# A change to a kernel

A Trainium2 kernel in Tile. Each change is traced through the code before it is run; then its result is given, and at the end why.

## The inputs

From the reference program:

~~~python
D_MODEL = 1024
BATCH = 1
SEQ = 512
DEPTH = 2
GRID_W = 64
CTX_LEN = 256
HEAD_DIM = 64
GROUP_WIDTH = D_MODEL // 4
D_MIX = 4 * GROUP_WIDTH
BLOCK = 128
WINDOW = 128
A_HEADS = GROUP_WIDTH // HEAD_DIM
A_KV = A_HEADS // 2
B_HEADS = GROUP_WIDTH // HEAD_DIM
B_KV = B_HEADS // 2
C_HEADS = GROUP_WIDTH // HEAD_DIM
C_DK = HEAD_DIM
C_DV = HEAD_DIM
C_CHUNK = 128
M_HEADS = GROUP_WIDTH // HEAD_DIM
M_HEADDIM = HEAD_DIM
M_GROUPS = 2
M_DSTATE = 128
M_CONV = 3
M_CHUNK = 128
M_WIDTH = M_HEADS * M_HEADDIM
CONV_CH = M_WIDTH + 2 * M_GROUPS * M_DSTATE
D_FF = 4 * D_MODEL
ROPE_BASE = 10000.0
EPS = 1e-6
SPLIT_SIZES = (
    A_HEADS * HEAD_DIM, A_KV * HEAD_DIM, A_KV * HEAD_DIM,
    B_HEADS * HEAD_DIM, B_KV * HEAD_DIM, B_KV * HEAD_DIM,
    C_HEADS * C_DK, C_HEADS * C_DK, C_HEADS * C_DV, C_HEADS * C_DV,
    4 * C_HEADS,
    M_WIDTH, M_WIDTH, M_GROUPS * M_DSTATE, M_GROUPS * M_DSTATE,
    2 * M_HEADS,
)
N_IN = int(sum(SPLIT_SIZES))
~~~

The reference program's inputs, by name, type and shape:

~~~text
x: float32 [1, 512, 1024]
c: float32 [1, 1024]
ctx: float32 [1, 256, 1024]
c_ctx: float32 [1024]
w_ada: float32 [2, 1024, 6144]
b_ada: float32 [2, 6144]
g_norm1: float32 [2, 1024]
g_norm2: float32 [2, 1024]
w_in: float32 [2, 1024, 3096]
sink_a: float32 [2, 4]
g_q_b: float32 [2, 64]
g_k_b: float32 [2, 64]
b_igate: float32 [2, 2, 4]
b_fgate: float32 [2, 2, 4]
g_mlstm: float32 [2, 256]
conv_w: float32 [2, 3, 768]
conv_b: float32 [2, 768]
a_log: float32 [2, 2, 4]
dt_bias: float32 [2, 2, 4]
d_skip: float32 [2, 4]
g_ssm: float32 [2, 256]
w_out: float32 [2, 1024, 1024]
w_ff1: float32 [2, 1024, 4096]
w_ff2: float32 [2, 4096, 1024]
g_final: float32 [1024]
~~~

## The kernel

This version passes the check below. Parts that the changes do not touch are left out, as marked.

~~~python
from contextlib import ExitStack
import concourse.bass as bass
import concourse.tile as tile
from concourse import mybir
from concourse._compat import with_exitstack
F32 = mybir.dt.float32
F32R = mybir.dt.float32r
I32 = mybir.dt.int32
BF16 = mybir.dt.bfloat16
AF = mybir.ActivationFunctionType
ALU = mybir.AluOpType
AX = mybir.AxisListType
PSUM = bass.MemoryType.PSUM
DRAM = bass.MemoryType.DRAM
P = 128
NL = 512
NX = 256
NT = NX + NL
NJ = NT // P
DEPTH = 2
EPS = 1e-6
BIG = 1e30
C_BADA, C_G1, C_G2, C_CW, C_CB, C_GM, C_GS, C_GB, C_GF = 0, 48, 56, 64, 82, 88, 90, 92, 94
NPC = 102
R_SINK, R_GATE, R_ALOG, R_DSK = 0, 4, 28, 36
NPR = 40
K_ID, K_LE, K_GE, K_HI, K_CV = 0, 128, 256, 384, 386
# ... lines 28 to 35 stand in the diff
    nc = tc.nc
    V, S, G, TE, SY = nc.vector, nc.scalar, nc.gpsimd, nc.tensor, nc.sync
    sb = ctx.enter_context(tc.tile_pool(name="sb", bufs=1))
    ps = ctx.enter_context(tc.tile_pool(name="ps", bufs=1, space=PSUM))
    dr = ctx.enter_context(tc.tile_pool(name="dr", bufs=1, space=DRAM))
    cnt = [0]
    def T(shape, dt=F32, tag=None, bufs=1, name=None):
        cnt[0] += 1
        nm = f"{name or tag}_{cnt[0]}"
        return sb.tile(list(shape), dt, tag=tag or nm, bufs=bufs, name=nm)
    slots = [0]
    def k6(role, shape, dt=F32, name="k6"):
        return T(shape, dt, f"k6_{slots[0][role]}", 1, name)
    def k3(shape, dt=F32R, name="k3"):
        return T(shape, dt, "k3", 16, name)
    def k4(shape, dt=F32, name="k4"):
        return T(shape, dt, "k4", 4, name)
    def ta(shape, dt=F32, name="ta"):
        return T(shape, dt, "ta", 5, name)
    def tf(shape, dt=F32, name="tf"):
        return T(shape, dt, "tf", 3, name)
    def th_(shape, dt=F32, name="th"):
        return T(shape, dt, "th", 4, name)
    def sm(shape, tag, dt=F32, bufs=1):
        return T(shape, dt, "s_" + tag, bufs, tag)
    def pt(shape, tag, bufs):
        cnt[0] += 1
        return ps.tile(list(shape), F32, tag=tag, bufs=bufs, name=f"{tag}_{cnt[0]}")
    def bulk(shape=(P, 512)):
        return pt(shape, "bulk", 2)
    def mx(shape=(P, 512)):
# ... lines 67 to 74 stand in the diff
            kw["bias"] = bias
        if accum is not None:
            kw["accum_out"] = accum
        return S.activation(o, i, f, scale=scale, **kw)
    def tt(o, a, b, op):
        return V.tensor_tensor(o, a, b, op)
    def ts(o, a, s1, s2_, op0, op1=None):
        if op1 is None:
            return V.tensor_scalar(o, a, s1, None, op0)
# ... lines 84 to 92 stand in the diff
    def bc(ap, shape, axis=-1):
        return ap.unsqueeze(len(ap.shape) if axis == -1 else axis).to_broadcast(list(shape))
    cs = T((P, NCST), name="cst")
    cc = sm((P, 8, 2), "cc")
# ... lines 97 to 105 stand in the diff
    mkn = T((P, P), BF16, name="mkn")
    pcs, prs, mods = [], [], []
    for l in range(DEPTH):
        pcs.append(T((P, NPC), name="pcol"))
        prs.append(T((P, NPR), name="prow"))
        mods.append(T((P, 2, 48), name="mod"))
# ... lines 112 to 115 left out
    act(sth, cc, AF.Tanh, scale=0.5)
    ts(sil, cc, 0.5, None, ALU.mult)
    stt(sil, sth, 1.0, sil, ALU.add, ALU.mult)
    silr = sm((P, 8, 4), "silr", F32R)
    V.tensor_copy(silr[:, :, 0:2], sil)
    tt(silr[:, :, 2:4], sil, silr[:, :, 0:2].bitcast(F32), ALU.subtract)
    sil2 = sm((P, 8, 4), "sil2")
    V.memset(sil2, 0.0)
    V.tensor_copy(sil2[:, :, 0:2], sil)
    V.tensor_copy(idb, ident)
# ... lines 126 to 142 stand in the diff
        v = sm((P, 24), "rv", bufs=2)[:, 0:n]
        y = sm((P, 24), "ry", bufs=2)[:, 0:n]
        w = sm((P, 24), "rw", bufs=2)[:, 0:n]
        ts(v, src, scale, eps, ALU.mult, ALU.add)
        ts(y.bitcast(I32), v.bitcast(I32), -0.5, float(0x5F3759DF), ALU.mult, ALU.add)
        for it in range(3):
            tt(w, y, y, ALU.mult)
            stt(w, w, -0.5, v, ALU.mult, ALU.mult)
# ... lines 151 to 157 stand in the diff
    raw_roles = [0, 1, 2, 4, 5, 6, 7, 8]
    def ada_first(i, cb):
        pt_ = s2()
        o, oc = pt_[0:4, 0, 0:256], pt_[:, 1, 0:4].rearrange("p (m v) -> p m v", v=2)
# ... lines 162 to 168 stand in the diff
            else:
                raw = k6(raw_roles[(2 * i + kh) % 8], (P, 4, 256), name="adaw")
                SY.dma_start(raw, wada[0, cb, kh])
                raws = [raw]
                rk = [raw[:, k, :] for k in range(4)]
            if mode == "D":
# ... lines 175 to 191 stand in the diff
            mm(oc[:, m, :], row[:, m * P:(m + 1) * P], cs[0:4, K_CV:K_CV + 2])
        tt(mods[0][:, :, 2 * cb:2 * cb + 2], oc.rearrange("p m v -> p v m"),
           pcs[0][:, C_BADA + 2 * cb:C_BADA + 2 * cb + 2].unsqueeze(1).to_broadcast([P, 2, 2]), ALU.add)
    ada_jobs = [(0, cb, (0, 1)) for cb in range(8, 24)]
    ada_jobs += [(1, cb, (0, 1) if cb < 8 else (0,)) for cb in range(24)]
    ada_state = {"i": 0, "pend": []}
    def ada_finish(keep=0):
        while len(ada_state["pend"]) > keep:
            l, cb, vs, accs = ada_state["pend"].pop(0)
# ... lines 201 to 207 stand in the diff
        i = ada_state["i"]
        ada_finish(keep)
        if i >= len(ada_jobs):
            return
        l, cb, vs = ada_jobs[i]
        with ExitStack() as st:
# ... lines 214 to 228 stand in the diff
                        if k > 0:
                            G.tensor_tensor(accs[vi], accs[vi], dst, ALU.add)
        ada_state["pend"].append((l, cb, vs, accs))
        ada_state["i"] = i + 1
    def feat(W, m, acts, sl):
        o = bulk((P, sl.stop - sl.start))
        ms = slice(m * P, (m + 1) * P)
        n = len(W)
        for k in range(n):
            h, lo = W[k]
            ah, al = acts[k]
            mm(o, h[:, ms], ah[:, sl], k == 0, False)
            mm(o, h[:, ms], al[:, sl], False, False)
            mm(o, lo[:, ms], ah[:, sl], False, k == n - 1)
        return o
    def tok_group(W, j, acts, n):
        o = bulk((P, n))
        js = slice(j * P, (j + 1) * P)
        for k in range(8):
            h, lo = W[k]
            ah, al = acts[k]
            mm(o, ah[:, js], h, k == 0, False)
            mm(o, ah[:, js], lo, False, False)
            mm(o, al[:, js], h, False, k == 7)
        return o
# ... lines 254 to 278 stand in the diff
        return s
    def norm_chunk(xv, sl, s, sh, row, h, lo, pool=False):
        t = ta((P, sl.stop - sl.start), name="xn")
        stt(t, xv, s, row, ALU.mult, ALU.mult)
        if pool:
            act(t, t, AF.Identity, bias=sh)
            act(h[:, sl], t, AF.Copy)
            G.tensor_tensor(lo[:, sl], t, h[:, sl].bitcast(F32), ALU.subtract)
            return
        act(h[:, sl], t, AF.Identity, bias=sh)
        stt(lo[:, sl], t, sh, h[:, sl].bitcast(F32), ALU.add, ALU.subtract)
    class Stream:
        def __init__(self):
            self.gen, self.credit, self.total = None, 0.0, 0.0
        def start(self, granules, total):
            assert self.gen is None
            self.gen, self.credit, self.total = self._run(granules), 0.0, total
        def _run(self, granules):
            nxt = granules[0][0]()
            for i, (_, groups) in enumerate(granules):
                W, nxt = nxt, None
                for gi, g in enumerate(groups):
                    if gi == PREF and i + 1 < len(granules):
                        nxt = granules[i + 1][0]()
                    yield from g(W)
                if nxt is None and i + 1 < len(granules):
# ... lines 305 to 310 stand in the diff
                except StopIteration:
                    self.gen = None
            if self.gen is None:
                self.credit = 0.0
        def flush(self):
            self.fill(1e9)
    stream = Stream()
    fill = stream.fill
    def g_feat(m, acts, sl, evac):
        def run(W):
            n = sl.stop - sl.start
            o = bulk((P, n))
            ms = slice(m * P, (m + 1) * P)
# ... lines 324 to 349 left out
    def g_do(f, t=0.05):
        def run(W):
            f()
            yield t
        return run
    xspill = dr.tile([P, 8, NL], F32, name="xspill")
    for l in range(DEPTH):
        slots[0] = MAPS[l]
        need = l < DEPTH - 1
        pc_, pr_, md = pcs[l], prs[l], mods[l]
# ... lines 360 to 378 stand in the diff
                s = norm_scale(l, v, C_G1, 8)
                for c in range(8):
                    norm_chunk(xr[c // 2][:, c % 2, sl], sl, s[:, c:c + 1], md[:, v, c:c + 1], row, *hs[c], pool=True)
# ... lines 382 to 390 stand in the diff
        def rotate(pp, g, a, rp):
            qs = tf((P, NL), name="qs")
            for b in range(4):
# ... lines 394 to 403 left out
        def put_q(src, eo, sl):
            E, O = eo[:, 0, sl], eo[:, 1, sl]
# ... lines 406 to 425 left out
        def attend_s(a, kv, j):
# ... lines 427 to 490 left out
            R = th_((P, P), name="R")
            V.tensor_copy(R.rearrange("p (e v) -> p e v", e=2), bc(den, (P, 2, 64)))
            return a, kv, j, blocks, Ps, R
        def attend_v(st, yt, mid, f):
# ... lines 495 to 524 left out
            tm = th_((P, P), name="tm")
            act(tm[0:64], pv[64:128, 0:P], AF.Copy)
            act(tm[64:128], pv[0:64, P:256], AF.Copy)
# ... lines 528 to 534 stand in the diff
            cur = [attend_s(a, *units[0])]
            fill(first)
            for i, (kv, j) in enumerate(units):
                st = cur[0]
                def mid():
                    if i + 1 < len(units):
# ... lines 541 to 546 stand in the diff
        VS = {a: k6(r, (P, 2, NJ, P), F32R, name="VS") for a, r in (("A", 4), ("B", 5))}
        for j in first_tok:
            o = tok_group(W, j, hs, 256)
# ... lines 550 to 553 left out
        W = granule(G_ABK, 0)
        khl["A"] = [k6(r, (P, 2, NT), F32R, name="KHL") for r in (6, 7)]
        pl = feat(W, 0, hs, LAT)
        put_k(rotate(pl, None, tf((P, NL), name="ra"), rp), khl["A"], LAT)
        put_k(feat(W, 0, hs, CTX), khl["A"], CTX)
        W = granule(G_AQ)
# ... lines 560 to 579 left out
        def gates():
# ... lines 581 to 599 left out
            ts(X[:, :, 0:8], u[:, :, 0:8], -1.0, None, ALU.mult)
            stt(X[:, :, 8:16], u[:, :, 8:16], -1.0, an.unsqueeze(1).to_broadcast([P, NJ, 8]), ALU.mult, ALU.mult)
            yield
# ... lines 603 to 609 stand in the diff
            tt(aS, GT[:, :, 0:8], cum[:, :, 0:8], ALU.subtract)
            R = th_((P, P), name="R")
            G.memset(R, 0.0)
            for d in range(2):
                V.tensor_copy(R[:, d * 32:d * 32 + 24].rearrange("p (j h) -> p j h", h=4), aS[:, :, d::2])
                V.tensor_copy(R[:, 64 + d * 32:88 + d * 32].rearrange("p (j h) -> p j h", h=4), cum[:, :, 8 + d::2])
            yield
            rt = bulk((P, P))
# ... lines 618 to 625 stand in the diff
            mm(me_ps[:, 24:48], RS[:, 0:1].to_broadcast([P, P]), cs[:, K_ID + 32:K_ID + 56])
            ME = sm((P, NJ, 8), "ME")
            for d in range(2):
# ... lines 629 to 672 left out
        t_lat, t_ctx, t_tok = 5.12, 2.56, 2.56
# ... lines 674 to 678 left out
            def run(o):
                if zs_[0] is None:
                    zs_[0] = k6(1, (P, NJ, 256), name="zs")
                tt(GT[:, j, :], o[:, 0:24], pr_[:, R_GATE:R_GATE + 24], ALU.add)
                if j in out_tok:
                    th = tf((P, 256), name="thz")
                    act(th, o[:, 24:280], AF.Tanh, scale=0.5)
                    stt(zs_[0][:, j, :], th, 1.0, o[:, 24:280], ALU.add, ALU.mult)
            return run
        def ev_conv(i, m, sl):
            def run(pp):
# ... lines 690 to 694 left out
                stt(uu[:, 1:n], pp[:, 0:n - 1], cwh[:, c:c + 1], uu[:, 1:n], ALU.mult, ALU.add)
                stt(uu[:, 0:n - 1], pp[:, 1:n], cwh[:, 12 + c:13 + c], uu[:, 0:n - 1], ALU.mult, ALU.add)
                th = tf((P, n), name="thd")
# ... lines 698 to 704 stand in the diff
            for m in range(2):
                for sl in ([LAT, CTX] if need or i < 2 else [LAT]):
                    gs.append(g_feat(m, hs, sl, ev_conv(i, m, sl)))
# ... lines 708 to 716 stand in the diff
        stream.flush()
        for _ in gsteps:
            pass
# ... lines 720 to 722 left out
        def ev_v(j):
            def run(o):
                if "v1" not in kv_t:
                    kv_t["v1"] = k6(0, (P, NJ, 4, 65), name="v1")
                    G.memset(kv_t["v1"][:, :, :, 64:65], 1.0)
                act(kv_t["v1"][:, j, :, 0:64], o.rearrange("p (h v) -> p h v", v=64), AF.Copy)
            return run
        def ev_c(name, role, m, sl, scale):
            def run(o):
                if name not in kv_t:
                    kv_t[name] = k6(role, (P, 2, NT), name=name)
                act(kv_t[name][:, m, sl], o, AF.Copy, scale=scale)
            return run
        grs = [(lambda: granule(G_CV), [g_tok(j, hs, 256, ev_v(j)) for j in first_tok] + [astep]),
               (lambda: granule(G_CK), [g_feat(m, hs, sl, ev_c("kT", 2, m, sl, 1.0)) for m in range(2) for sl in (LAT, CTX)] + [astep]),
# ... lines 738 to 743 stand in the diff
        for j in range(NJ):
            for src, dst, e in ((fX, xtok, 0), (fB, btok, 1)):
                xp = mx((P, 256))
# ... lines 747 to 756 left out
        for st in range(5):
# ... lines 758 to 780 left out
        raws = [d_raw(out_tok[0])]
# ... lines 782 to 821 left out
        yD = k6(4, (P, 2, NT), name="yD")
        for j in out_tok:
            js = slice(j * P, (j + 1) * P)
            ts(zs[:, j, :], zs[:, j, :], ssD[:, j:j + 1], None, ALU.mult)
            yp = mx((P, 256))
            for m in range(2):
# ... lines 828 to 835 stand in the diff
        kB = k6(1, (P, NT), name="kB")
        qB = k6(7, (P, 2, NT), name="qB")
        rp = load_rope()
        def ev_o(j):
            return lambda o: act(tho[:, j, :], o, AF.Tanh, scale=0.5)
        def norm_b(dst, sl, g, sqs):
            def run(pp):
                sq = tf((P, sl.stop - sl.start), name="bsq")
                act(sq, pp, AF.Square)
                if sl is LAT:
                    rotate(pp, g, dst, rp)
                else:
                    act(dst, pp, AF.Copy, scale=g)
                sqs.append(sq)
            return run
        def rms_b(sl, sqs, use):
            def run():
                sq = sqs.pop()
                nj = (sl.stop - sl.start) // P
                kc = bulk((P, nj, 2))
                for i in range(nj):
                    mm(kc[:, i, :], sq[:, i * P:(i + 1) * P], cs[:, K_HI:K_HI + 2])
                kr = sm((P, 8), "kr", bufs=2)[:, 0:2 * nj]
                rsq(kr, kc.rearrange("p j h -> p (j h)"), 1.0 / 64.0, EPS)
                use(kr, nj)
            return run
        def use_k(sl):
            def run(kr, nj):
                R = tf((P, nj, P), name="kR")
                V.tensor_copy(R.rearrange("p j (h v) -> p (j h) v", v=64), bc(kr, (P, 2 * nj, 64)))
                kRs.append(R)
            return run
        def apply_k(sl):
            def run():
                R = kRs.pop()
                n = sl.stop - sl.start
                kw = bulk((P, n))
                for i in range(n // P):
                    TE.transpose(kw[:, i * P:(i + 1) * P], R[:, i, :], ident)
                tt(kB[:, sl], kB[:, sl], kw, ALU.mult)
            return run
        def use_q(m, sl):
            def run(kr, nj):
                j0 = sl.start // P
                ts(rq[:, j0:j0 + nj, 2 * m:2 * m + 2], kr.rearrange("p (j h) -> p j h", h=2), 0.125, None, ALU.mult)
            return run
        kRs, sqk, sqq = [], [], []
        grs = [(lambda: granule(G_CO), [g_tok(j, hs, 256, ev_o(j)) for j in out_tok] + [astep])]
# ... lines 884 to 891 left out
        for sl in (CTX, LAT):
            gs.append(g_do(rms_b(sl, sqk, use_k(sl)), 0.5))
            gs.append(g_do(apply_k(sl), 0.5))
# ... lines 895 to 900 stand in the diff
            kp = mx((P, 256))
            for m in range(2):
                TE.transpose(kp[:, m * P:(m + 1) * P], kT[:, m, j * P:(j + 1) * P], ident)
# ... lines 904 to 908 left out
        for st in range(5):
# ... lines 910 to 934 left out
        for ji, j in enumerate(out_tok):
# ... lines 936 to 952 left out
            fill(2 * fC_)
            num = s2()
            for e in range(2):
# ... lines 956 to 983 stand in the diff
            yn = tho[:, j, :].rearrange("p (h v) -> p h v", v=64)
            G.tensor_tensor(yn, yn, bc(ssC[:, 4 * j:4 * j + 4], (P, 4, 64)), ALU.mult)
            yp = mx((P, 256))
            for m in range(2):
# ... lines 988 to 996 stand in the diff
            put_k(kB[:, sl], khl["B"], sl)
        for m in range(2):
# ... lines 999 to 1093 stand in the diff
        def ffn2(b, at):
            sls = segs_out if need else (HALVES if b == 7 else [LAT])
            def part(W, cb, sl):
                for m in range(2):
                    n = sl.stop - sl.start
                    pp = bulk() if n == NL or b == 7 else mx((P, n))
                    pp = pp[:, 0:n]
                    ms = slice(m * P, (m + 1) * P)
                    for k in range(4):
                        h, lo = W[k]
# ... lines 1104 to 1130 left out
    for sl in HALVES:
        row = rms_row(lambda c: xr[c // 2][:, c % 2, sl], 256)
# ... lines 1133 to 1138 left out
def _arrange(inputs):
# ... lines 1140 to 1142 left out
    def feat(t):
        return t.T.reshape(8, 128, -1).transpose(1, 0, 2)
    r["xin"] = np.concatenate([feat(a["ctx"][0]), feat(a["x"][0])], axis=2)
    r["cin"] = np.stack([a["c"][0].reshape(8, 128).T, a["c_ctx"].reshape(8, 128).T], axis=2)
    def blocks(w, n):
        d, k, m = w.shape
        return w.reshape(d, k // 512, 4, 128, m // n, n).transpose(0, 4, 1, 3, 2, 5)
# ... lines 1150 to 1152 left out
        for part in range(2):
# ... lines 1154 to 1158 left out
    def run(start, n):
        return np.arange(start, start + n)
# ... lines 1161 to 1163 left out
    eqf = np.concatenate([run(64 * h, 64) for h in eq])
    gates = [2048 + (2 * d + p) * 4 + h for p in range(2) for h in eq for d in range(2)] + hd(3088)
    w = a["w_in"]
    c0 = np.concatenate([np.array(gates), run(2320, 256)])
    r["win0"] = w[:, :, c0].reshape(-1, 8, 128, 280).transpose(0, 2, 1, 3)
    order = [run(1024, 256), run(1280, 256), 1792 + eqf, run(2064, 256), run(2576, 256), run(2832, 256),
# ... lines 1170 to 1176 stand in the diff
    def cols(v):
        return v.reshape(-1, 128).T
    pc, pr = [], []
    for l in range(depth):
# ... lines 1181 to 1204 left out
def kernel(**inputs):
# ... lines 1206 to 1210 left out
    arrays, args = {}, []
    for name in _INS:
        v = laid[name]
        arrays[f"in_{name}_dram"] = v
# ... lines 1215 to 1221 stand in the diff
    return _np.ascontiguousarray(got.transpose(2, 1, 0)).reshape(1, 512, 1024)
~~~

## The check

Each version is built for the chip and then run in the instruction-level simulator with its race detector on. The run must end, and the outputs must be finite and agree with the reference within bounds. A version can fail by a data race, a semaphore race, a deadlock, NaN or inf, wrong values, a read of memory that it has not written, or a refusal by the build. The simulator fills memory that was never written with NaN and refuses most reads of bytes that still belong to an earlier tile. Tile gives a tile its slot at its first write; tiles of one tag take their slots in the order in which the code first writes them, while other ready work may be reordered; a deadlock over slots is found when the kernel is built. The race detector takes semaphore waits and drains, with what follows from them, as order. Queue order serves between TensorE's matmuls and transposes, except in the row-tile case below; on another engine it does not order a compute instruction's write after an earlier compute instruction's read, whatever the distance. It also counts as data races, when nothing orders them, two engines on one PSUM bank and 32-partition quadrant, reads included; two matmuls from different row tiles of one tiling mode into one bank and quadrant; and two Pool instructions in which different Q7 cores both read or both write the same 16 partitions, the cores being counted from each operand's start partition. A wait on an engine's compute instruction covers its earlier compute instructions. Most reads of SBUF or PSUM bytes last written under another tensor's name are refused, padding included.

## Change 1, to the kernel above

~~~diff
--- before.py
+++ after.py
@@ -28,8 +28,24 @@
 NCST = 388
 G_CQ, G_CK, G_CO, G_DX, G_DB, G_DC, G_CV, G_AQ, G_ABK, G_BQ, G_ABV = range(11)
 ADA_FIRST = "PD"
-MAN = 0
 PREF = 1
+FC = (3.0, 1.5, 3.0, 4.0)
+ADAN = 16
+ADAACT = (range(8), ())
+NACC = 4
+NADAP = 2
+NWH = 6
+NWR = 4
+ADAW = 1
+NADAR = 2
+LAGS = (None, None, None, None)
+WIN0 = "V"
+WIN1 = "V"
+WA0 = "V"
+WF0 = "V"
+WF1 = "V"
+XPOS = 0
+NPOOL = 2
 ORDERS = ([0, 1, 2, 3, 4, 5], [1, 0, 5, 4, 3, 2])
 @with_exitstack
 def tile_hybrid_backbone(ctx, tc, xin, cin, wada, win0, win, wout, wf1, wf2, pcol, prow, cst, rope, out, dbg=None, stop=None):
@@ -67,8 +83,11 @@
         return pt(shape, "mx", 2)
     def s2():
         return pt((P, 2, 512), "s2", 2)
+    last_mm, marks, lag = [None], [], [None]
     def mm(o, l, r, start=True, stop=True):
-        return TE.matmul(o, lhsT=l, rhs=r, start=start, stop=stop)
+        i = TE.matmul(o, lhsT=l, rhs=r, start=start, stop=stop)
+        last_mm[0] = i.ins
+        return i
     def act(o, i, f, bias=None, scale=1.0, accum=None):
         kw = {}
         if bias is not None:
@@ -84,9 +103,6 @@
         return V.tensor_scalar(o, a, s1, s2_, op0, op1)
     def stt(o, a, s, b, op0, op1):
         return V.scalar_tensor_tensor(o, a, s, b, op0, op1)
-    def dump(name, ap):
-        if dbg is not None and name in dbg:
-            SY.dma_start(dbg[name], ap)
     def mark(name):
         if dbg is not None and hasattr(dbg, "mark"):
             dbg.mark(name)
@@ -97,9 +113,9 @@
     SY.dma_start(cc, cin)
     SY.dma_start(cs, cst)
     ident = cs[:, K_ID:K_ID + P]
-    ones = T((P, P), name="ones")
+    ones = T((P, 1), name="ones")
     G.memset(ones, 1.0)
-    zer = T((P, P), name="zer")
+    zer = T((P, 1), name="zer")
     G.memset(zer, 0.0)
     idb = T((P, P), BF16, name="idb")
     mkp = T((P, P), BF16, name="mkp")
@@ -126,17 +142,24 @@
     ts(mkp, cs[:, K_LE:K_LE + P], BIG, -BIG, ALU.mult, ALU.add)
     ts(mkn, cs[:, K_GE:K_GE + P], BIG, -BIG, ALU.mult, ALU.add)
     last_dma = [None]
+    wphase, WMODE = ["in"], {}
     def wload(srcs):
         res = []
-        for src in srcs:
+        for si, src in enumerate(srcs):
             _, nk, n = src.shape
-            raw = T((P, nk, n), F32, "wraw", 2)
-            last_dma[0] = SY.dma_start(raw, src).ins
-            h = T((P, nk, n), F32R, "wh", 3)
-            lo = T((P, nk, n), F32R, "wl", 3)
-            act(h, raw, AF.Copy)
-            tt(lo, raw, h.bitcast(F32), ALU.subtract)
-            res += [(h[:, k, :], lo[:, k, :]) for k in range(nk)]
+            mode = WMODE[wphase[0]]
+            mode = mode[si % len(mode)]
+            step = 2 if n <= 256 else 1
+            for k in range(0, nk, 2):
+                h = T((P, 2, n), F32R, "wh", NWH)
+                lo = T((P, 2, n), F32R, "wl", NWH)
+                for q in range(0, 2, step):
+                    raw = T((P, step, n), F32, "wraw", NWR)
+                    last_dma[0] = SY.dma_start(raw, src[:, k + q:k + q + step, :]).ins
+                    hv, lv = h[:, q:q + step], lo[:, q:q + step]
+                    act(hv, raw, AF.Copy)
+                    (V if mode == "V" else G).tensor_tensor(lv, raw, hv.bitcast(F32), ALU.subtract)
+                res += [(h[:, q, :], lo[:, q, :]) for q in range(2)]
         return res
     def rsq(out_, src, scale, eps):
         n = src.shape[1]
@@ -151,7 +174,7 @@
             stt(out_ if it == 2 else y, w, 1.5, y, ALU.add, ALU.mult)
     LAT = slice(NX, NT)
     CTX = slice(0, NX)
-    MAPS = (tuple(range(12)), (2, 6, 10, 3, 8, 7, 1, 5, 9, 4, 0, 11))
+    MAPS = (tuple(range(12)), (7, 1, 5, 3, 9, 2, 6, 10, 8, 4, 0, 11))
     XIN_ROLES, XOUT_ROLES = (3, 9, 10, 11), (3, 4, 0, 11)
     slots[0] = MAPS[0]
     xr = [k6(r, (P, 2, NT), name="x") for r in XIN_ROLES]
@@ -162,7 +185,7 @@
         for kh in range(2):
             mode = ADA_FIRST[(2 * i + kh) % len(ADA_FIRST)]
             if i == 7:
-                raws = [T((P, 2, 256), F32, "adar", 2) for _ in range(2)]
+                raws = [T((P, 2, 256), F32, "wraw", NWR) for _ in range(2)]
                 for q in range(2):
                     SY.dma_start(raws[q], wada[0, cb, kh][:, 2 * q:2 * q + 2, :])
                 rk = [raws[k // 2][:, k % 2, :] for k in range(4)]
@@ -175,17 +198,16 @@
                 for k in range(4):
                     mm(o, sil2[:, 4 * kh + k, :], rk[k], kh == 0 and k == 0, kh == 1 and k == 3)
                 continue
-            h = T((P, 4, 256), F32R, "wh", 3)
-            lo = T((P, 4, 256), F32R, "wl", 3)
             E_ = G if mode == "P" else V
-            for q, raw in enumerate(raws):
-                w = 4 // len(raws)
-                qs_ = slice(q * w, q * w + w)
-                act(h[:, qs_], raw, AF.Copy)
-                E_.tensor_tensor(lo[:, qs_], raw, h[:, qs_].bitcast(F32), ALU.subtract)
-            for k in range(4):
-                mm(o, silr[:, 4 * kh + k, :], h[:, k, :], kh == 0 and k == 0, False)
-                mm(o, silr[:, 4 * kh + k, :], lo[:, k, :], False, kh == 1 and k == 3)
+            for k in range(0, 4, 2):
+                h = T((P, 2, 256), F32R, "wh", NWH)
+                lo = T((P, 2, 256), F32R, "wl", NWH)
+                w = raws[k // 2] if i == 7 else raws[0][:, k:k + 2]
+                act(h, w, AF.Copy)
+                E_.tensor_tensor(lo, w, h.bitcast(F32), ALU.subtract)
+                for q in range(2):
+                    mm(o, silr[:, 4 * kh + k + q, :], h[:, q, :], kh == 0 and k + q == 0, False)
+                    mm(o, silr[:, 4 * kh + k + q, :], lo[:, q, :], False, kh == 1 and k + q == 3)
         row = tf((4, 256), name="adarow")
         act(row, o, AF.Copy)
         for m in range(2):
@@ -201,7 +223,7 @@
             ap_ = bulk((P, 2, 2))
             for vi, v in enumerate(vs):
                 for m in range(2):
-                    mm(ap_[:, vi, m:m + 1], accs[vi][:, m * P:(m + 1) * P], ones[:, 0:1])
+                    mm(ap_[:, vi, m:m + 1], accs[vi][:, m * P:(m + 1) * P], ones)
             for vi, v in enumerate(vs):
                 tt(mods[l][:, v, 2 * cb:2 * cb + 2], ap_[:, vi, :], pcs[l][:, C_BADA + 2 * cb:C_BADA + 2 * cb + 2], ALU.add)
     def ada_step(keep=1, gate=None):
@@ -214,15 +236,15 @@
             st.enter_context(tc.high_priority(offset=-1000000))
             if gate is not None:
                 st.enter_context(tc.issue_after(gate))
-            accs = [sm((P, 256), "acc", bufs=4) for _ in vs]
-            for k2 in range(4):
-                w = T((P, 2, 256), F32, "adar", 2)
-                SY.dma_start(w, wada[l, cb, k2 // 2][:, (k2 % 2) * 2:(k2 % 2) * 2 + 2, :])
+            accs = [sm((P, 256), "acc", bufs=NACC) for _ in vs]
+            for k2 in range(8 // ADAW):
+                w = T((P, ADAW, 256), F32, "adar", NADAR)
+                SY.dma_start(w, wada[l, cb, k2 * ADAW // 4][:, (k2 * ADAW) % 4:(k2 * ADAW) % 4 + ADAW, :])
                 for vi, v in enumerate(vs):
-                    for kk in range(2):
-                        k = 2 * k2 + kk
-                        dst = accs[vi] if k == 0 else T((P, 256), F32, "adap", 2)
-                        if l == 0:
+                    for kk in range(ADAW):
+                        k = ADAW * k2 + kk
+                        dst = accs[vi] if k == 0 else T((P, 256), F32, "adap", NADAP)
+                        if k % 8 in ADAACT[l]:
                             act(dst, w[:, kk, :], AF.Copy, scale=sil[:, k, v:v + 1])
                         else:
                             G.tensor_tensor(dst, w[:, kk, :], sil[:, k, v:v + 1].to_broadcast([P, 256]), ALU.mult)
@@ -254,25 +276,32 @@
     def split_act(src, h, lo, sl):
         act(h[:, sl], src, AF.Copy)
         tt(lo[:, sl], src, h[:, sl].bitcast(F32), ALU.subtract)
+    class Rms:
+        def __init__(self, n, E=None):
+            self.n, self.E, self.acc = n, E or V, None
+        def add(self, x):
+            q = tf((P, self.n), name="sq")
+            act(q, x, AF.Square)
+            if self.acc is None:
+                self.acc = q
+            else:
+                self.E.tensor_tensor(self.acc, self.acc, q, ALU.add)
+        def row(self):
+            nj = self.n // P
+            col = mx((P, nj))
+            for i in range(nj):
+                mm(col[:, i:i + 1], self.acc[:, i * P:(i + 1) * P], ones)
+            r = sm((P, 4), "rc", bufs=2)
+            rsq(r[:, 0:nj], col, 1.0 / 1024.0, EPS)
+            row = mx((P, self.n))
+            for i in range(nj):
+                mm(row[:, i * P:(i + 1) * P], r[:, i:i + 1].to_broadcast([P, P]), ident)
+            return row
     def rms_row(xv, n):
-        nj = n // P
-        acc = tf((P, n), name="ssq")
+        st = Rms(n)
         for c in range(8):
-            if c == 0:
-                act(acc, xv(c), AF.Square)
-            else:
-                q = tf((P, n), name="sq")
-                act(q, xv(c), AF.Square)
-                tt(acc, acc, q, ALU.add)
-        col = mx((P, nj))
-        for i in range(nj):
-            mm(col[:, i:i + 1], acc[:, i * P:(i + 1) * P], ones[:, 0:1])
-        r = sm((P, 4), "rc", bufs=2)
-        rsq(r[:, 0:nj], col, 1.0 / 1024.0, EPS)
-        row = mx((P, n))
-        for i in range(nj):
-            mm(row[:, i * P:(i + 1) * P], r[:, i:i + 1].to_broadcast([P, P]), ident)
-        return row
+            st.add(xv(c))
+        return st.row()
     def norm_scale(l, v, g0, sc0, cs_=slice(0, 8)):
         s = sm((P, 8), "sc", bufs=4)
         stt(s[:, cs_], mods[l][:, v, sc0 + cs_.start:sc0 + cs_.stop], 1.0, pcs[l][:, g0 + cs_.start:g0 + cs_.stop], ALU.add, ALU.mult)
@@ -305,6 +334,17 @@
                     nxt = granules[i + 1][0]()
         def fill(self, t):
             self.credit += t
+            self.total -= t
+            if lag[0] is None or t > 1e8:
+                return self._emit()
+            marks.append(last_mm[0])
+            if len(marks) <= lag[0]:
+                return self._emit()
+            keep = last_mm[0]
+            with tc.issue_after(marks[-1 - lag[0]]):
+                self._emit()
+            last_mm[0] = keep
+        def _emit(self):
             while self.credit > 0 and self.gen is not None:
                 try:
                     self.credit -= next(self.gen)
@@ -360,19 +400,32 @@
         first_tok = [2, 3, 4, 5, 0, 1]
         out_tok = first_tok if need else list(range(2, 6))
         segs_out = [LAT, CTX] if need else [LAT]
+        WMODE = {"in": (WIN0, WIN1)[l], "a": (WA0, WIN1)[l], "f": (WF0, WF1)[l]}
+        wphase[0] = "in"
         mark(f"L{l}norm1")
         hs = [(k3((P, NT), name="h"), k3((P, NT), name="hl")) for _ in range(8)]
         if l == 0:
+            def start_x():
+                for q in range(4):
+                    SY.dma_start(xr[q], xin[:, 2 * q:2 * q + 2, :])
+                for sl in (LAT, CTX):
+                    row = rms_row(lambda c: xr[c // 2][:, c % 2, sl], sl.stop - sl.start)
+                    for c in range(8):
+                        xv = xr[c // 2][:, c % 2, sl]
+                        tt(xv, xv, row, ALU.mult)
             for q in range(4):
-                SY.dma_start(xr[q], xin[:, 2 * q:2 * q + 2, :])
-            rows = {v: rms_row(lambda c, sl=sl: xr[c // 2][:, c % 2, sl], sl.stop - sl.start) for sl, v in ((LAT, 0), (CTX, 1))}
-            for q in range(4):
-                ada_first(2 * q, 4 + q)
-                ada_first(2 * q + 1, q)
+                for i in range(2):
+                    if 2 * q + i == XPOS:
+                        start_x()
+                    ada_first(2 * q + i, (4 + q, q)[i])
                 for sl, v in ((LAT, 0), (CTX, 1)):
                     s = norm_scale(l, v, C_G1, 8, slice(2 * q, 2 * q + 2))
                     for c in (2 * q, 2 * q + 1):
-                        norm_chunk(xr[c // 2][:, c % 2, sl], sl, s[:, c:c + 1], md[:, v, c:c + 1], rows[v], *hs[c])
+                        xv, hv = xr[c // 2][:, c % 2, sl], hs[c][0][:, sl]
+                        sc, sh = s[:, c:c + 1], md[:, v, c:c + 1]
+                        act(hv, xv, AF.Identity, bias=sh, scale=sc)
+                        ts(xv, xv, sc, sh, ALU.mult, ALU.add)
+                        (G if (c + v) % 2 == NPOOL else V).tensor_tensor(hs[c][1][:, sl], xv, hv.bitcast(F32), ALU.subtract)
         else:
             for sl, v in ((LAT, 0), (CTX, 1)):
                 row = rms_row(lambda c: xr[c // 2][:, c % 2, sl], sl.stop - sl.start)
@@ -382,9 +435,6 @@
             for q in range(4):
                 SY.dma_start(xspill[:, 2 * q:2 * q + 2, :], xr[q][:, :, LAT])
         xr = None
-        for c in range(8):
-            if l == 0:
-                dump(f"h{c}", hs[c][0].bitcast(F32))
         def granule(g, m=None):
             ms = slice(0, 256) if m is None else slice(m * P, (m + 1) * P)
             return wload([win[l, g, kh][:, :, ms] for kh in range(2)])
@@ -528,7 +578,7 @@
             tt(tm[0:64], pv[0:64, 0:P], tm[0:64], ALU.add)
             tt(tm[64:128], pv[64:128, P:256], tm[64:128], ALU.add)
             tt(yt[:, js], pv[:, 256:384], tm, ALU.mult)
-        def attention(a, y, first, last):
+        def attention(a, y, first, last, done=None):
             units = [(kv, j) for kv in range(2) for j in out_tok]
             nf = sum(2 if j < 2 else (4 if a == "B" else 3) for _, j in units) + len(units)
             f = (stream.total - first - last) / nf
@@ -541,6 +591,8 @@
                         cur[0] = attend_s(a, *units[i + 1])
                 attend_v(st, y[:, kv, :], mid, f)
                 fill(f)
+                if done is not None:
+                    done(kv, j)
         mark(f"L{l}inA")
         rp = load_rope()
         W = granule(G_ABV)
@@ -603,7 +655,7 @@
             cp = bulk((P, 192))
             mm(cp[:, 0:48], cs[:, K_LE:K_LE + P], X[:, :, 0::2])
             mm(cp[:, 48:96], cs[:, K_GE:K_GE + P], X[:, :, 1::2])
-            mm(cp[:, 96:192], ones, X)
+            mm(cp[:, 96:192], ones.to_broadcast([P, P]), X)
             for d in range(2):
                 V.tensor_copy(cum[:, :, d::2], cp[:, d * 48:(d + 1) * 48].rearrange("p (j c) -> p j c", j=NJ))
             V.tensor_copy(tot, cp[:, 96:192].rearrange("p (j c) -> p j c", j=NJ))
@@ -618,8 +670,8 @@
             TE.transpose(rt, R, ident)
             RS = th_((P, P), name="RS")
             V.tensor_copy(RS, rt)
-            V.tensor_tensor_scan(RS[0:24, :], zer[0:24, 0:P], rt[0:24, :], -BIG, op0=ALU.add, op1=ALU.max)
-            V.tensor_tensor_scan(RS[32:56, ::-1], zer[32:56, 0:P], rt[32:56, ::-1], -BIG, op0=ALU.add, op1=ALU.max)
+            V.tensor_tensor_scan(RS[0:24, :], zer[0:24].to_broadcast([24, P]), rt[0:24, :], -BIG, op0=ALU.add, op1=ALU.max)
+            V.tensor_tensor_scan(RS[32:56, ::-1], zer[32:56].to_broadcast([24, P]), rt[32:56, ::-1], -BIG, op0=ALU.add, op1=ALU.max)
             yield
             me_ps = bulk((P, 48))
             mm(me_ps[:, 0:24], RS[:, 127:128].to_broadcast([P, P]), cs[:, K_ID:K_ID + 24])
@@ -698,7 +750,7 @@
                 act(th, uu, AF.Tanh)
                 stt(uu, th, 1.0, uu, ALU.add, ALU.mult)
             return run
-        grs = [(lambda: wload([win0[l][:, 0:3], win0[l][:, 3:6], win0[l][:, 6:8]]),
+        grs = [(lambda: wload([win0[l]]),
                 [g_tok(j, hs, 280, ev_z(j)) for j in first_tok] + [gstep, astep])]
         for i, g in enumerate((G_DX, G_DB, G_DC)):
             gs = []
@@ -708,9 +760,8 @@
                 gs.append(gstep)
             grs.append((lambda g=g: granule(g), gs + [astep]))
         stream.start(grs, 6 * 2.8 + 4 * (t_lat + t_ctx) + 2 * (t_lat + (t_ctx if need else 0)))
-        man = ExitStack()
-        if MAN:
-            man.enter_context(tc.manual_schedule(engines={mybir.EngineType.PE}))
+        wphase[0] = "a"
+        lag[0] = LAGS[0]
         mark(f"L{l}attnA")
         yA = k6(3, (P, 2, NT), name="yA")
         attention("A", yA, 6.0, 8.0)
@@ -738,6 +789,7 @@
                (lambda: granule(G_CQ), [g_feat(m, hs, sl, ev_c("qT", 6, m, sl, 0.125)) for m in range(2) for sl in segs_out] + [astep])]
         stream.start(grs, 6 * t_tok + 2 * (t_lat + t_ctx) + 2 * (t_lat + (t_ctx if need else 0)))
         fD_ = stream.total / (12 * 0.5 + 5 * 1.5 + nout * 3.0 + 4)
+        lag[0] = LAGS[1]
         mark(f"L{l}Dstate")
         xtok = k6(11, (P, NJ, 256), name="xtok")
         btok = k6(6, (P, NJ, 256), name="btok")
@@ -828,8 +880,6 @@
                 TE.transpose(yp[:, m * P:(m + 1) * P], zs[:, j, m * P:(m + 1) * P], ident)
             for m in range(2):
                 act(yD[:, m, js], yp[:, m * P:(m + 1) * P], AF.Copy, scale=pc_[:, C_GS + m:C_GS + m + 1])
-        if l == 0:
-            dump("yD", yD)
         stream.flush()
         kT, qT, v1 = kv_t["kT"], kv_t["qT"], kv_t["v1"]
         tho = k6(11, (P, NJ, 256), name="tho")
@@ -895,6 +945,7 @@
         grs.append((lambda: granule(G_ABK, 1), gs + [astep]))
         stream.start(grs, nout * t_tok + 2 * (t_lat + (t_ctx if need else 0)) + t_lat + t_ctx + 4)
         fC_ = stream.total / (6 * 0.5 + 5 * 1.5 + nout * 3.0 + 4)
+        lag[0] = LAGS[2]
         mark(f"L{l}Cstate")
         ktok = k6(9, (P, NJ, 256), name="ktok")
         for j in range(NJ):
@@ -956,28 +1007,64 @@
                 for q in range(2):
                     for d in range(2):
                         mm(num[:, e, q * 130 + d * 65:q * 130 + d * 65 + 65], MB[:, d, 2 * e + q, :], v1[:, j, 2 * e + q, :])
-            y = k4((P, 2, 4, 65), name="yc")
             iv = inter[:, :, 0:260].rearrange("p e (c v) -> p e c v", v=65)
             nv = num[:, :, 0:260].rearrange("p e (c v) -> p e c v", v=65)
             dpv = E4[:, 2, j].rearrange("p (e c) -> p e c", e=2)
-            tt(y, iv, bc(dpv, (P, 2, 4, 65)), ALU.mult)
-            tt(y, y, nv, ALU.add)
-            y8 = y.rearrange("p e c v -> p (e c) v")
             den = sm((P, 8), "den", bufs=2)
-            stt(den, y8[:, :, 64], -1.0, y8[:, :, 64], ALU.mult, ALU.max)
+            de = den.rearrange("p (e c) -> p e c", e=2)
+            tt(de, iv[:, :, :, 64], dpv, ALU.mult)
+            tt(de, de, nv[:, :, :, 64], ALU.add)
+            stt(den, den, -1.0, den, ALU.mult, ALU.max)
             tt(den, den, E4[:, 3, j], ALU.max)
             V.reciprocal(den, den)
-            tt(y8[:, :, 0:64], y8[:, :, 0:64], bc(den, (P, 8, 64)), ALU.mult)
+            y8 = ta((P, 8, 64), name="yc")
+            y = y8.rearrange("p (e c) v -> p e c v", e=2)
+            tt(y, iv[:, :, :, 0:64], bc(dpv, (P, 2, 4, 64)), ALU.mult)
+            tt(y, y, nv[:, :, :, 0:64], ALU.add)
+            tt(y8, y8, bc(den, (P, 8, 64)), ALU.mult)
             yh = y8.rearrange("p (h d) v -> p h d v", d=2)
             ys_ = ta((P, 4, 64), name="ys")
-            G.tensor_tensor(ys_, yh[:, :, 0, 0:64], yh[:, :, 1, 0:64], ALU.add)
+            G.tensor_tensor(ys_, yh[:, :, 0], yh[:, :, 1], ALU.add)
             sq = ta((P, 4, 64), name="sqc")
             act(sq, ys_, AF.Square)
             V.tensor_reduce(ssC[:, 4 * j:4 * j + 4], sq, AX.X, ALU.add)
             stt(tho[:, j, :], tho[:, j, :], 1.0, ys_.rearrange("p h v -> p (h v)"), ALU.add, ALU.mult)
+        stream.flush()
+        asl = slice(0 if need else NX, NT)
+        HALVES = [slice(NX, NX + 256), slice(NX + 256, NT)]
+        ys = [None] * 8
+        def split_y(i, src):
+            hh, ll = k3((P, NT), name="yh"), k3((P, NT), name="yl")
+            split_act(src[:, asl], hh, ll, asl)
+            ys[i] = (hh, ll)
+        xr = []
+        def load_x():
+            q = len(xr)
+            xr.append(k6(XOUT_ROLES[q], (P, 2, NT), name="x"))
+            if l == 0:
+                SY.dma_start(xr[q], xin[:, 2 * q:2 * q + 2, :])
+            else:
+                SY.dma_start(xr[q][:, :, LAT], xspill[:, 2 * q:2 * q + 2, :])
+        def add_res(pp, sl, c, gi):
+            xv = xr[c // 2][:, c % 2, sl]
+            stt(xv, pp, md[:, 0 if sl.start >= NX else 1, gi + c:gi + c + 1], xv, ALU.mult, ALU.add)
+        def ev_res(sl, c, gi):
+            return lambda o: add_res(o, sl, c, gi)
+        for i, yy in ((0, yA), (6, yD)):
+            for m in range(2):
+                split_y(i + m, yy[:, m, :])
+            load_x()
+        load_x()
+        grs = []
+        for idx, part in (((0, 1, 6, 7), 0), ((4, 5), 1)):
+            for cb in range(4):
+                grs.append((lambda cb=cb, part=part: wload([wout[l, cb, part][:, 0:len(((0, 1, 6, 7), (4, 5))[part])]]),
+                            [(lambda W, m=m, sl=sl, cb=cb, idx=idx: g_feat(m, [ys[i] for i in idx], sl, ev_res(sl, 2 * cb + m, 16))(W))
+                             for m in range(2) for sl in segs_out]))
+        stream.start(grs, 6 * (t_lat + (t_ctx if need else 0)))
         t4 = slice(4 * tsl.start, 4 * NJ)
         rsq(ssC[:, t4], ssC[:, t4], 1.0 / 64.0, EPS)
-        fill(4 * fC_)
+        fill(FC[0])
         yC = k6(8, (P, 2, NT), name="yC")
         for j in out_tok:
             js = slice(j * P, (j + 1) * P)
@@ -988,9 +1075,8 @@
                 TE.transpose(yp[:, m * P:(m + 1) * P], tho[:, j, m * P:(m + 1) * P], ident)
             for m in range(2):
                 act(yC[:, m, js], yp[:, m * P:(m + 1) * P], AF.Copy, scale=gmh[:, m:m + 1])
-        if l == 0:
-            dump("yC", yC)
-        stream.flush()
+            fill(FC[1])
+        load_x()
         mark(f"L{l}inB")
         khl["B"] = [k6(r, (P, 2, NT), F32R, name="KHL") for r in (9, 2)]
         for sl in (LAT, CTX):
@@ -999,95 +1085,111 @@
             eos["B", m] = k6((6, 10)[m], (P, 2, NT), F32R, name="EO")
             for sl in segs_out:
                 put_q(qB[:, m, sl], eos["B", m], sl)
-        asl = slice(0 if need else NX, NT)
-        ys = [None] * 8
-        def split_y(i, src):
-            hh, ll = k3((P, NT), name="yh"), k3((P, NT), name="yl")
-            split_act(src[:, asl], hh, ll, asl)
-            ys[i] = (hh, ll)
-        for i, yy in ((4, yC), (6, yD)):
-            for m in range(2):
-                split_y(i + m, yy[:, m, :])
-        xr = [k6(r, (P, 2, NT), name="x") for r in XOUT_ROLES[1:]]
-        for i, yy in ((0, yA),):
-            for m in range(2):
-                split_y(i + m, yy[:, m, :])
-        xr = [k6(XOUT_ROLES[0], (P, 2, NT), name="x")] + xr
-        for q in range(4):
-            if l == 0:
-                SY.dma_start(xr[q], xin[:, 2 * q:2 * q + 2, :])
-            else:
-                SY.dma_start(xr[q][:, :, LAT], xspill[:, 2 * q:2 * q + 2, :])
-        def add_res(pp, sl, c, gi):
-            xv = xr[c // 2][:, c % 2, sl]
-            stt(xv, pp, md[:, 0 if sl.start >= NX else 1, gi + c:gi + c + 1], xv, ALU.mult, ALU.add)
-        def ev_res(sl, c, gi):
-            return lambda o: add_res(o, sl, c, gi)
-        grs = [(lambda cb=cb: wload([wout[l, cb, 1]]),
-                [g_feat(m, ys[4:8], sl, ev_res(sl, 2 * cb + m, 16)) for m in range(2) for sl in segs_out]) for cb in range(4)]
-        stream.start(grs, 4 * (t_lat + (t_ctx if need else 0)))
+        for m in range(2):
+            split_y(4 + m, yC[:, m, :])
+        fill(FC[2])
+        lag[0] = LAGS[3]
         mark(f"L{l}attnB")
         yB = k6(8, (P, 2, NT), name="yB")
-        attention("B", yB, 5.0, 0.0)
+        yS = {}
+        def split_b(m, sl):
+            if m not in yS:
+                yS[m] = k6((7, 1)[m], (P, 2, NT), F32R, name="yS")
+            split_act(yB[:, m, sl], yS[m][:, 0, :], yS[m][:, 1, :], sl)
+        def done_b(kv, j):
+            if j == 5:
+                split_b(kv, LAT)
+            if j == 1:
+                split_b(kv, CTX)
+        attention("B", yB, FC[3], 0.0, done_b)
         stream.flush()
         ada_step()
-        man.close()
         mark(f"L{l}wout")
-        HALVES = [slice(NX, NX + 256), slice(NX + 256, NT)]
-        for m in range(2):
-            split_y(2 + m, yB[:, m, :])
-        late = []
+        NE = NX + 2
+        h2 = [(k3((P, NE + NL), name="h"), k3((P, NE + NL), name="hl")) for _ in range(8)]
+        fsegs = [(LAT, slice(NE, NE + NL), 0), (CTX, slice(0, NX), 1)] if need else [(HALVES[0], slice(0, 256), 0), (HALVES[1], slice(NE, NE + 256), 0)]
+        sc2 = [norm_scale(l, v, C_G2, 32) for v in range(2 if need else 1)]
+        for c in range(8):
+            sh = md[:, 0:2, 24 + c] if need else md[:, 0:1, 24 + c].to_broadcast([P, 2])
+            act(h2[c][0][:, NX:NE], sh, AF.Copy)
+            tt(h2[c][1][:, NX:NE], sh, h2[c][0][:, NX:NE].bitcast(F32), ALU.subtract)
+        ysb = [(yS[m][:, 0, :], yS[m][:, 1, :]) for m in range(2)]
+        rms, rowt, late = [Rms(sl.stop - sl.start, G) for sl, _, _ in fsegs], [], []
+        def x_chunk(i, c):
+            sl, d, v = fsegs[i]
+            xv, sc = xr[c // 2][:, c % 2, sl], sc2[v][:, c:c + 1]
+            h, lo = h2[c]
+            act(h[:, d], xv, AF.Copy, scale=sc)
+            stt(lo[:, d], xv, sc, h[:, d].bitcast(F32), ALU.mult, ALU.subtract)
+            rms[i].add(xv)
+        def out_part(W, cb, i):
+            for m in range(2):
+                add_res(feat(W, m, ysb, fsegs[i][0]), fsegs[i][0], 2 * cb + m, 16)
+                x_chunk(i, 2 * cb + m)
+        def put_row(i):
+            sl = fsegs[i][0]
+            row = rms[i].row()
+            if need or i == 0:
+                rowt.append(tf((P, sl.stop - sl.start if need else NL), name="row"))
+            act(rowt[-1] if need else rowt[0][:, i * 256:i * 256 + 256], row, AF.Copy)
         for cb in range(4):
-            W = wload([wout[l, cb, 0]])
-            sls = segs_out if need else HALVES
-            for i, sl in enumerate(sls):
-                if cb >= 1 and i == len(sls) - 1:
-                    late.append((W, cb, sl))
-                    continue
-                for m in range(2):
-                    add_res(feat(W, m, ys[0:4], sl), sl, 2 * cb + m, 16)
-        for W, cb, sl in late:
-            for m in range(2):
-                add_res(feat(W, m, ys[0:4], sl), sl, 2 * cb + m, 16)
+            W = wload([wout[l, cb, 1][:, 2:4]])
+            out_part(W, cb, 0)
+            if cb >= 1:
+                late.append((W, cb))
+            else:
+                out_part(W, cb, 1)
+        put_row(0)
+        for W, cb in late:
+            out_part(W, cb, 1)
+        put_row(1)
         if l == 0:
-            while ada_state["i"] < 16:
+            while ada_state["i"] < ADAN:
                 ada_step()
             ada_finish()
-            for q in range(4):
-                dump(f"x{q}", xr[q])
+        wphase[0] = "f"
         mark(f"L{l}ffn")
-        h2 = [(k3((P, NT), name="h"), k3((P, NT), name="hl")) for _ in range(8)]
-        for sl in segs_out if need else HALVES:
-            v = 0 if sl.start >= NX else 1
-            row = rms_row(lambda c: xr[c // 2][:, c % 2, sl], sl.stop - sl.start)
-            s = norm_scale(l, v, C_G2, 32)
-            for c in range(8):
-                norm_chunk(xr[c // 2][:, c % 2, sl], sl, s[:, c:c + 1], md[:, v, 24 + c:25 + c], row, *h2[c], pool=c % 2 == 1)
-        AT_ROLES = ((8, 7, 1, 5), (9, 2, 6, 10))
+        AT_ROLES = ((9, 2, 6, 10), (8, 7, 1, 5))
+        psegs = [(0, slice(NE, NE + NL)), (1, slice(0, NE))] if need else [(0, slice(0, NE)), (1, slice(NE, NE + 256))]
         def ffn1(b):
             rl = AT_ROLES[b % 2]
             at = [(k6(rl[2 * i], (P, 2, NT), F32R, name="ah"), k6(rl[2 * i + 1], (P, 2, NT), F32R, name="al")) for i in range(2)]
             for cb in range(2):
                 W = wload([wf1[l, 2 * b + cb, kh] for kh in range(2)])
-                if cb:
-                    ada_step()
-                for m in range(2):
-                    o = s2()
+                if cb or b < 16 - ADAN:
+                    ada_step(0 if b == 1 and cb else 1)
+                os_ = [s2(), s2()] if b == 0 else None
+                ks = [(m, [i], k) for i in range(2) for m in range(2) for k in range(8)] if b == 0 else [(m, [0, 1], k) for m in range(2) for k in range(8)]
+                for m, pi, k in ks:
+                    if b > 0 and k == 0:
+                        o = s2()
+                    elif b == 0:
+                        o = os_[m]
                     ms = slice(m * P, (m + 1) * P)
-                    parts = [(o[:, 0, :], LAT)] + ([(o[:, 1, 0:NX], CTX)] if need else [])
-                    if not need and b == 0:
-                        parts = [(o[:, i, 0:256], sl) for i, sl in enumerate(HALVES)]
-                    for k in range(8):
-                        h, lo = W[k]
-                        for pp, sl in parts:
-                            mm(pp, h[:, ms], h2[k][0][:, sl], k == 0, False)
-                            mm(pp, h[:, ms], h2[k][1][:, sl], False, False)
-                        for pp, sl in parts:
-                            mm(pp, lo[:, ms], h2[k][0][:, sl], False, k == 7)
+                    h, lo = W[k]
+                    parts = [(o[:, psegs[i][0], 0:psegs[i][1].stop - psegs[i][1].start], psegs[i][1]) for i in pi]
+                    for pp, sl in parts:
+                        mm(pp, h[:, ms], h2[k][0][:, sl], k == 0, False)
+                        mm(pp, h[:, ms], h2[k][1][:, sl], False, False)
+                    for pp, sl in parts:
+                        mm(pp, lo[:, ms], h2[k][0][:, sl], False, k == 7)
+                    if k < 7 or pi[-1] == 0:
+                        continue
                     r = k4((P, NT), name="relu")
+                    bs = sm((P, 2), "bs", bufs=4)
                     ah, al = at[cb][0][:, m, :], at[cb][1][:, m, :]
-                    for pp, sl in parts:
-                        act(r[:, sl], pp, AF.Relu)
+                    if need:
+                        V.tensor_copy(bs, o[:, 1, NX:NE])
+                        evs = [(o[:, 0, :], LAT, 0), (o[:, 1, 0:NX], CTX, 1)]
+                    else:
+                        V.tensor_copy(bs, o[:, 0, NX:NE])
+                        evs = [(o[:, :, 0:256], LAT, 0)]
+                    for pp, sl, v in evs:
+                        rv, rw = r[:, sl], rowt[v]
+                        if not need:
+                            rv, rw = rv.rearrange("p (i n) -> p i n", i=2), rw.rearrange("p (i n) -> p i n", i=2)
+                        tt(rv, pp, rw, ALU.mult)
+                        act(r[:, sl], r[:, sl], AF.Relu, bias=bs[:, v:v + 1])
                         tt(r[:, sl], r[:, sl], r[:, sl], ALU.mult)
                         split_act(r[:, sl], ah, al, sl)
             return [(at[f // 2][0][:, f % 2, :], at[f // 2][1][:, f % 2, :]) for f in range(4)]
@@ -1170,7 +1272,7 @@
              1536 + eqf, heads(0, 4), np.concatenate([heads(256, 2), heads(768, 2)]), heads(512, 4),
              np.concatenate([run(384, 128), run(896, 128)])]
     r["win"] = blocks(w[:, :, np.concatenate(order)], 256)
-    r["wout"] = blocks(a["w_out"][:, np.concatenate([run(0, 512), 512 + eqf, run(768, 256)])], 256)
+    r["wout"] = blocks(a["w_out"][:, np.concatenate([run(0, 256), run(768, 256), 512 + eqf, run(256, 256)])], 256)
     r["wf1"] = blocks(a["w_ff1"], 256)
     r["wf2"] = blocks(a["w_ff2"], 256).transpose(0, 2, 1, 3, 4, 5)
     depth = w.shape[0]
@@ -1215,7 +1317,7 @@
         args.append(nc.dram_tensor(f"in_{name}_dram", v.shape, mybir.dt.from_np(v.dtype), kind="ExternalInput").ap())
     for i, (shape, dtype) in enumerate(_OUTS):
         args.append(nc.dram_tensor(f"out_{i}_dram", shape, mybir.dt.from_np(_np.dtype(dtype)), kind="ExternalOutput").ap())
-    with tile.TileContext(nc, schedule_with_timeline_sim=True) as tc:
+    with tile.TileContext(nc, schedule_with_timeline_sim=False) as tc:
         tile_hybrid_backbone(tc, *args)
     r = _run(nc, [arrays], core_ids=[0])
     got = r.results[0]["out_0_dram"]
~~~

### Trace

1. Hunks in order.
- Constants: `NWH=6`, `NWR=4`, `ADAW=1`, `NADAR=2`, `NPOOL=2`, every `LAGS` entry None, weight modes all "V".
- `mm` records its instruction; `dump` removed.
- `ones`, `zer` shrink to (P,1), used through broadcasts.
- `wload`, `ada_first`: tiles per two k-slices, tags wh/wl 6 slots, wraw 4.
- `ada_step`: adar (P,1,256); ScalarE multiply in layer 0, Pool in layer 1.
- `Rms` class on tags tf, mx, s_rc.
- `MAPS[1]` changes; `fill` gains a lag path.
- Layer 0 norm1 runs in place on `xr`.
- `attention` gains `done`; the C epilogue is rewritten on tag ta.
- The wout stream starts earlier, row order A, D, C, B; `yS` on roles 7, 1.
- `h2` widens to 770 columns; norm2 is folded into `ffn1`; `AT_ROLES` swapped.
- `schedule_with_timeline_sim=False`.

2. Does `wload` see `WMODE`? The layer loop sits in the same function as `wphase, WMODE = ["in"], {}`, so the later assignment rebinds the closure variable. `lag[0]` stays None, so `fill` always takes `return self._emit()`. `(c + v) % 2 == NPOOL` is never true; VectorE does the subtract.

3. wh/wl slots. A granule of 8 k-slices takes 4 tiles, all live across its groups; the prefetch at `PREF = 1` asks for 4 more against 6 slots. Tiles 5 and 6 get slots at once; 7 and 8 wait for the current granule's last matmuls. Those depend on bulk evacuations on ScalarE and VectorE. Tile gives the slot at the first write and may reorder other ready work, so the evacuations pass the waiting `act(hv, raw, AF.Copy)`. The evacuations write no wh, wl or wraw tile, so tag order does not hold them. `win0[l]` has n=280: step 1, 8 raw tiles through 4 slots, each freed by its own split. In the wout tail each `wload([wout[l, cb, 1][:, 2:4]])` is one tile, and `late` holds three of six.

4. Space, per partition. Before: wraw 2×4096, wh and wl 3×4096 each, adar 2×2048 = 36864. After: wh, wl 6×2240 each = 26880; wraw 4×2048 = 8192; adar 2×1024 = 2048; total 37120. `wf2` slices come from left-out lines; n=256 follows from `blocks(..., 256)`. k3 grows from 3072 to 3080 bytes (3104 at 32-byte padding) ×16, at most 512 more. k4 falls from 4160... `(2,4,65)` is 2080 bytes, below relu's 3072, so k4 is unchanged. `ones` and `zer` return about 960 bytes. The net is near zero.

5. Broadcast operands. `mm(cp[:, 96:192], ones.to_broadcast([P, P]), X)` puts an fp32 step-0 free pattern on the stationary side; partitions still come from dim 0, and the column sum is the same. The scans read `zer[32:56]` from SBUF and `rt[32:56]` from PSUM: one SBUF input, one PSUM input, same start partition. `G.memset` writes all 128 partitions of both.

6. tf slots (3) in the wout tail, layer 0. `x_chunk(0,0)` makes acc0; `x_chunk(0,1)` a transient q; `out_part(W,0,1)` makes acc1. Two are held, one rotates. `put_row(0)`: `row()` reads acc0 in its `col` matmuls, then `rowt[0]` is written; live are acc1 and row0, with one for q. `put_row(1)` adds row1. During the FFN two are held in layer 0, one in layer 1. Every q is written before row0 in code order and is freed by its Pool add. The final `rms_row` needs acc and q, which fit beside `rowt[0]`.

7. Pool chain `self.E.tensor_tensor(self.acc, self.acc, q, ALU.add)`: SBUF operands all starting at partition 0, so each core keeps its 16 partitions. `row()` uses TensorE, VectorE and mx, never Pool on PSUM.

8. k3 slots (16). `hs` holds 16 until the last C-stream granule, emitted by the new `stream.flush()` ahead of `split_y`. `ys` takes 8, then 4 for C. `h2` takes 16: its first writes at columns NX:NE wait for `ys`, whose last readers are stream groups flushed earlier.

9. Can a `ys[4]` be captured while None? The lambda builds `[ys[i] for i in idx]` when the group runs. Start credit: `fill(3.0)` plus 1.5 per j gives 12 in layer 0, 9 in layer 1. Total is 6×7.68 = 46.08, of which part 0 would be two thirds, 30.7 (layer 1: 20.5 of 30.72). The yields in `g_feat` are left out; at the declared totals part 1 starts after `split_y(4 + m, ...)`.

10. wout order. Host rows: A 0:256, D 768:1024, C `512+eqf`, B 256:512. Block part 0 holds A,A,D,D against `idx (0,1,6,7)`; part 1 `[0:2]` is C against ys 4,5; `[2:4]` is B against `ysb`. Consistent.

11. k6 roles. `load_x` role 3 follows the split of yA (role 3), role 4 that of yD, role 0 follows v1's last read in the C loop, role 11 comes after the yC loop releases `tho`. Groups on `xr[3]` need cb=3, beyond credit 12. Layer 0 output slots 3,4,0,11 equal `MAPS[1]` at roles 3,9,10,11: 3,4,0,11, so `xr` keeps its slots; in layer 1 those roles are reused only after the `xspill` DMA. `yS` uses role 7 (qB, consumed by `put_q`) and role 1 (kB, consumed by `put_k`). `at` for b=0 takes 9,2,6,10, free after attention B; b=1 takes 8,7,1,5 after `out_part`.

12. In-place norm1. `start_x` scales `xr` by row; `ts` then overwrites it. Layer 0's residual is reloaded from `xin` in `load_x`. hi = round(xv·sc+sh), lo = VectorE value minus hi, so the sum is the VectorE value.

13. `done_b`. Order 2,3,4,5,0,1: at j=5 LAT is complete, at j=1 CTX is. Layer 1 never reaches j=1 and reads only `HALVES` of `yS`.

14. `h2` coverage. Layer 0: CTX 0:256, shift 256:258, LAT 258:770, all written; `psegs` read exactly these. Layer 1: 0:256, 256:258, 258:514, read as `slice(0, NE)` and `slice(NE, NE+256)`. Outputs are ≤512 columns in separate banks of `o`. Float32r widths 258, 256, 512 are even; whether the offset of 258 elements is refused, the Trainium skill does not say beyond element alignment, which holds.

15. FFN algebra: W·(x·sc·row + sh) = row·W(x·sc) + W·sh. `bs` column v is W·sh_v; layer 1 duplicates v=0. `tt(rv, pp, rw)` has one PSUM input. All readers of `o` are VectorE. For b=0, `pi=[0]` trips skip evacuation; at `pi=[1]`, k=7 both banks are complete. `start` flags clear only their own bank.

16. ada timing. Layer 0 needs mods columns 16..23 (cb 8..11) at the first `add_res`, earlier than before, and 24..39 (cb 12..19) at `sc2`, now ahead of `ada_finish()`. Jobs finished by `sc2` must number 12, so `ada_step` must have been called 13 times with keep=1. Printed: 4 asteps in the D stream, 3 in the C-input stream, at least 2 in the next, one `ada_step()`: 10. The definition of `astep` and lines 560–579, 884–891 are left out; Q-B granule there plausibly adds more, but it is not shown. At the first `add_res`, 9 calls finish cb 8..15, enough. `sc2` reads columns 32..39, cb 16..19; ten calls finish jobs 0..8, up to cb 16. If `astep` steps once and no hidden call exists, `norm_scale(l, v, C_G2, 32)` reads unwritten mods; the count cannot be closed from the printed lines. Layer 1: 24 jobs; in `ffn1` one step per b gives 8 in layer 0's FFN, calls in left-out lines aside; `b < 16 - ADAN` is never true, so this cadence is unchanged.

17. Weighing. Layout, slots and algebra close. The open item is step 16: before the change `while ada_state["i"] < 16` and `ada_finish()` stood ahead of the norm2 reads; now they stand after `sc2` and the `md[:, 0:2, 24 + c]` reads. The printed calls give 10 where 13 are needed. Hidden calls likely supply that count. The riskiest access is that `mods` read, likely closed by this count. The forecast is a pass.

Verdict before the run: it passes the check (chance of passing: 66 in 100).

### Result

The version passed the check.

## Why change 1 passed

A near version read memory that it had not written, or went out of bounds:

~~~text
RuntimeError: Attempt to read data for sbuf tensor mod_13_81 (id: 18) accessed memory that's partially uninitialized
~~~

From that version to this one:

~~~diff
--- before.py
+++ after.py
@@ -1111,5 +1111,5 @@
         sc2 = [norm_scale(l, v, C_G2, 32) for v in range(2 if need else 1)]
         for c in range(8):
-            sh = md[:, 0:2, 24 + c]
+            sh = md[:, 0:2, 24 + c] if need else md[:, 0:1, 24 + c].to_broadcast([P, 2])
             act(h2[c][0][:, NX:NE], sh, AF.Copy)
             tt(h2[c][1][:, NX:NE], sh, h2[c][0][:, NX:NE].bitcast(F32), ALU.subtract)
~~~

The exposed place is the new pair of shift columns `NX:NE` in `h2`, read from `md`. The code decides the case: `ada_jobs += [(1, cb, (0, 1) if cb < 8 else (0,)) for cb in range(24)]`, and `ada_finish` writes `mods[l][:, v, 2 * cb:2 * cb + 2]` only for the listed `v`. In layer 1, row v=1 therefore has columns 0..15 written and 16..47 never written. Layer 0's jobs all carry `(0, 1)`.

The near version's `sh = md[:, 0:2, 24 + c]` reads v=1, columns 24..31, in layer 1 too. Counting the `T` calls (cst 1 through mkn 7, then pcol, prow and mod twice), `mod_13` is `mods[1]`. That fits the message's "partially uninitialized": v=0 was written, v=1 was not. The message names no instruction; the reader is likely `act(h2[c][0][:, NX:NE], sh, AF.Copy)`.

This version takes `md[:, 0:1, 24 + c].to_broadcast([P, 2])` when `need` is false, so both columns come from the written row. The original kernel was safe because it took `v` from the segment, which is 0 for `HALVES`. Layer 1 uses only `bs[:, 0:1]`, so the stale column would likely not reach the output on a chip (not run).

The trace in hindsight. Right partly by another cause: step 15 noted "layer 1 duplicates v=0" but never tied it to `ada_jobs`; step 17 ranked ada timing riskiest.

`ada_finish(keep)` runs before the append, so n calls with keep=1 finish n−2 jobs.
- Step 16, "called 13 times": 14. "9 calls finish cb 8..15": cb 8..14. "ten calls finish jobs 0..8, up to cb 16": jobs 0..7, up to cb 15.
- Step 17, "13 are needed": 14.
- Step 6, "Every q is written before row0": six follow it, from `late`.

Steps 9, 11, 16 and 17 rested on left-out lines (`g_feat` yields, `astep`). The pass settles, for the simulator only, that enough ada steps precede `sc2`, that `ys[4]` is set in time, and that the build fits.

To carry over. When a change adds or widens a read of a table that a job list fills piecewise, here both `v` rows of `md`, list per layer which rows and columns the jobs write. Compare the whole read range against that list, including entries whose result goes unused.
